# A change to a kernel

A Trainium2 kernel in raw Bass. Each change is traced through the code before it is run; then its result is given, and at the end why.

## The inputs

From the reference program:

~~~python
D_MODEL = 1024
BATCH = 1
SEQ = 512
DEPTH = 2
N_MEM = 256
EPS = 1e-6
POOL_WINDOWS = (2, 4, 8, 16)
POOL_MAX_W = max(POOL_WINDOWS)
POOL_GROUPS = len(POOL_WINDOWS)
POOL_WIDTH = D_MODEL // 2
POOL_GROUP_DIM = POOL_WIDTH // POOL_GROUPS
SGU_WIDTH = D_MODEL // 2
SGU_GROUPS = 4
SGU_GROUP_DIM = SGU_WIDTH // SGU_GROUPS
SGU_CHUNK = 128
EVEN_IN = POOL_WIDTH + 2 * SGU_WIDTH
DIL_HEADS = 8
DIL_HEAD_DIM = 64
DIL_WIDTH = DIL_HEADS * DIL_HEAD_DIM
DIL_PAIRS = ((128, 1), (512, 4), (2048, 16))
DIL_BLOCK = 128
ROPE_THETA = 500000.0
ROPE_DIM = DIL_HEAD_DIM // 4
RET_HEADS = 4
RET_HEAD_DIM = 128
RET_WIDTH = RET_HEADS * RET_HEAD_DIM
RET_CHUNK = 128
RET_THETA = 10000.0
ODD_SIZES = (DIL_WIDTH, DIL_WIDTH, DIL_WIDTH, RET_WIDTH, RET_WIDTH, RET_WIDTH, RET_WIDTH)
ODD_IN = sum(ODD_SIZES)
XATTN_HEADS = 4
XATTN_HEAD_DIM = D_MODEL // XATTN_HEADS
D_FF = -(-8 * D_MODEL // (3 * 256)) * 256
N_EVEN = (DEPTH + 1) // 2
N_ODD = DEPTH // 2
_drawn_inputs = setup_inputs
def setup_inputs(seed: int = 0) -> dict:
    key = jax.random.key(seed)
    ks = iter(jax.random.split(key, 32))
    f32 = jnp.float32
    def normal(shape, fan_in):
        return jax.random.normal(next(ks), shape, f32) * (fan_in ** -0.5)
    def gain(shape):
        return 1.0 + 0.02 * jax.random.normal(next(ks), shape, f32)
    return {
        "x": jax.random.normal(next(ks), (BATCH, SEQ, D_MODEL), f32),
        "mem": jax.random.normal(next(ks), (BATCH, N_MEM, D_MODEL), f32),
        "even_mix_norm": gain((N_EVEN, D_MODEL)),
        "even_w_in": normal((N_EVEN, D_MODEL, EVEN_IN), D_MODEL),
        "pool_w": normal((N_EVEN, POOL_GROUPS, POOL_GROUP_DIM, POOL_GROUP_DIM), POOL_GROUP_DIM),
        "pool_scale": gain((N_EVEN, POOL_WIDTH)),
        "sgu_norm": gain((N_EVEN, SGU_WIDTH)),
        "sgu_w": normal((N_EVEN, SGU_GROUPS, SGU_CHUNK, SGU_CHUNK), SGU_CHUNK),
        "sgu_b": gain((N_EVEN, SGU_GROUPS, SGU_CHUNK)),
        "even_w_out": normal((N_EVEN, POOL_WIDTH + SGU_WIDTH, D_MODEL), POOL_WIDTH + SGU_WIDTH),
        "odd_mix_norm": gain((N_ODD, D_MODEL)),
        "odd_w_in": normal((N_ODD, D_MODEL, ODD_IN), D_MODEL),
        "odd_w_out": normal((N_ODD, DIL_WIDTH + RET_WIDTH, D_MODEL), DIL_WIDTH + RET_WIDTH),
        "xattn_norm": gain((DEPTH, D_MODEL)),
        "mem_norm": gain((DEPTH, D_MODEL)),
        "xattn_wq": normal((DEPTH, D_MODEL, D_MODEL), D_MODEL),
        "xattn_wkv": normal((DEPTH, D_MODEL, 2 * D_MODEL), D_MODEL),
        "xattn_wo": normal((DEPTH, D_MODEL, D_MODEL), D_MODEL),
        "ffn_norm": gain((DEPTH, D_MODEL)),
        "ffn_w_gate_up": normal((DEPTH, D_MODEL, 2 * D_FF), D_MODEL),
        "ffn_w_down": normal((DEPTH, D_FF, D_MODEL), D_FF),
        "final_norm": gain((D_MODEL,)),
    }
def setup_inputs(seed=0):
    import zlib
    import numpy as np
    out = dict(_drawn_inputs(seed))
    spreads = {}
    factors = {'even_mix_norm': 3.057,
     'pool_scale': 4.463,
     'sgu_norm': 8.0,
     'sgu_b': 6.559,
     'odd_mix_norm': 4.555,
     'xattn_norm': 8.0,
     'mem_norm': 8.0,
     'ffn_norm': 3.24,
     'final_norm': 2.754}
    for name, (base, spread) in spreads.items():
        noise = np.random.default_rng([zlib.crc32(name.encode()), seed]).standard_normal(out[name].shape)
        drawn = base * np.exp(spread * noise) if base else spread * noise
        out[name] = __import__('jax').numpy.asarray(drawn.astype(out[name].dtype))
    for name, factor in factors.items():
        out[name] = (out[name] * factor).astype(out[name].dtype)
    return out
~~~

## The kernel

This version passes the check below. Parts that the changes do not touch are left out, as marked.

~~~python
from contextlib import ExitStack
import numpy as np
import concourse.bass as bass
from concourse import mybir
F32 = mybir.dt.float32
F32R = mybir.dt.float32r
ACT = mybir.ActivationFunctionType
ALU = mybir.AluOpType
AX = mybir.AxisListType
P = 128
D = 1024
S = 512
M = 256
KT = D // P
# ... lines 15 to 19 left out
LAYERS = 2
RING = 4
# ... lines 22 to 31 left out
PLAIN = 4
PAIRS = FT - PLAIN
# ... lines 34 to 38 left out
FOLDS = KT // 2
# ... lines 40 to 44 left out
PLAIN_K = 16
# ... lines 46 to 55 left out
A_DN, A_F = 2 * PLAIN, 2 * PLAIN + KT
# ... lines 57 to 60 left out
STEP_B = {1: 0, 7: 1, 6: 2, 2: 3, 4: 4, 5: 5, 3: 6}
# ... lines 62 to 74 left out
TURNED = 5
X_ORDER = (("xs", 0), ("xs", 1), ("xt", 0), ("xs", 2), ("xt", 1), ("xs", 3), ("xt", 2), ("xt", 3))
def aux_plan():
    who, at = [], {}
    def add(name, s):
        at[name] = len(who)
# ... lines 81 to 83 left out
    for layer in range(LAYERS):
# ... lines 85 to 116 left out
def program(nc, d):
    who, aux_at = aux_plan()
    with ExitStack() as ctx:
        def sem(name):
            return ctx.enter_context(nc.semaphore(name))
        def fixed(name, shape, dt=F32):
            return ctx.enter_context(nc.sbuf_tensor(name, shape, dt))
        base = (nc.sbuf_base + 31) // 32 * 32
        fixed("arena", [P, 136 * 256])
        def at(name, kib, shape, dt=F32):
            return nc.alloc_sbuf_tensor_at(name, shape, dt, offset=int(base + kib * 1024))
        act_f = at("act_f", 0, [P, FT, S])
# ... lines 129 to 134 stand in the diff
        t_lo = at("t_lo", 32, [P, 3, UW], F32R)
        t_last = at("t_last", 40, [P, UW])
        t_hi = at("t_hi", 44, [P, 3, UW], F32R)
        un = at("un", 12, [P, KT, S])
        uf_hi = at("uf_hi", 32, [P, KT, S], F32R)
        uf_lo = at("uf_lo", 48, [P, KT, S], F32R)
        s_f = [at(f"s_f{e}", 68 - 12 * e, [P, 3, S]) for e in range(2)]
        s_lo = [at(f"s_lo{e}", 68 - 12 * e, [P, 3, S], F32R) for e in range(2)]
        s_hi = [at(f"s_hi{e}", 74 - 12 * e, [P, 3, S], F32R) for e in range(2)]
        b_hi = at("b_hi", 80, [P, 7, 4, S // 2], F32R)
# ... lines 145 to 193 left out
        hT = fixed("hT", [P, KT, S])
# ... lines 195 to 198 left out
        tmp = fixed("tmp", [P, 4, S])
        copy_1, copy_u, copy_7 = tmp[:, 2, 0:S // 2], tmp[:, 2, S // 2:S], tmp[:, 3, 0:S // 2]
# ... lines 201 to 207 left out
        rstd_row = fixed("rstd_row", [P, S])
# ... lines 209 to 239 left out
        acc_drained = sem("acc_drained")
# ... lines 241 to 304 left out
        fold_done = sem("fold_done")
        fcopied = sem("fcopied")
        fquarter_ready = sem("fquarter_ready")
        fold_added = sem("fold_added")
# ... lines 309 to 314 left out
        dve_step = sem("dve_step")
# ... lines 316 to 332 left out
        def slot_free(eng, n, i=None):
            ends, count = used[n]
            eng.wait_ge(fold_done if ends == "fold" else product_done if ends is None else acc_done if ends else unit_used,
# ... lines 336 to 367 left out
        def quarter_at(layer, q, c):
            order = (11, 21, 22) if q % PAIRS < PAIRS - 1 else (11, 22, 21)
            return 3 * (PAIRS * layer + q) + order.index(c) + 1
# ... lines 371 to 385 left out
        def b_raw(m):
            if m in (1, 2, 3):
                return un[:, 0 if m == 1 else 4:4 if m == 1 else 8, half(0 if m < 3 else 1)]
            return b_f[:, STEP_B[m], :, :]
        def half(e):
            return slice(e * (S // 2), (e + 1) * (S // 2))
        def act_hi_tiles(k, n=1):
            return act_hi[:, k - PLAIN_K:k - PLAIN_K + n, :]
        def order_of(layer, i):
            return LAST_ORDER if (layer, i) == (LAYERS - 1, FOLDS - 1) else FOLD_ORDER
        def fold_at(layer, i, m):
            return 7 * (FOLDS * layer + i) + order_of(layer, i).index(m) + 1
        def fold_copy_at(layer, i, m):
            return 3 * (FOLDS * layer + i) + {1: 1, 7: 2, 6: 3}[m]
        def fold_quarter_at(layer, i, c):
            order = (11, 21, 22) if (layer, i) == (LAYERS - 1, FOLDS - 1) else (11, 22, 21)
            return 3 * (FOLDS * layer + i) + order.index(c) + 1
        def folded(layer, i):
            return 3 * (FOLDS * layer + i + 1)
        short = {F_UNIT[layer] + F_DN + j for layer in range(LAYERS) for j in range(KT)}
        def unit_cols(n):
            return slice(0, DFF - 2 * UW if n in short else UW)
        def plain_unit(layer, j):
            return F_UNIT[layer] + F_DN + j
        def fold_unit(layer, i, m=1):
            return F_UNIT[layer] + F_FOLD + 4 * i + FOLD_UNIT[m]
        def fold_number(layer, i):
            return FOLDS * layer + i
        def fold_sums_at(layer, i, m):
            return 3 * fold_number(layer, i) + {6: 1, 5: 2, 3: 3}[m]
        def fold_bank(layer, i, m):
            e = {2: 2, 4: 1, 7: 1}.get(m, 0)
# ... lines 418 to 425 stand in the diff
            if m in (7, 5, 6):
                return fb_f[:, (7, 5, 6).index(m), :, :]
            k, c = fold_half(m)
            return act_f[:, k, c]
        def fold_high(m):
            if m in (7, 5, 6):
                return fb_hi[:, (7, 5, 6).index(m), :, :]
            k, c = fold_half(m)
            return fold_hi[:, k, c]
        def fold_low(m):
            if m in (7, 5, 6):
                return fb_lo[:, (7, 5, 6).index(m), :, :]
            k, c = fold_half(m)
            return act_lo[:, k, c]
        used, mid = [], [0]
        def rows_used(t, tiles, per=1):
            for j in range(tiles):
                for e in range(per):
                    mid[0] += e < per - 1
                    used.append((e == per - 1, t + j + 1 if e == per - 1 else mid[0]))
        def cols_used(t, tiles):
            for q in range(4):
                mid[0] += q < 3
                used.append((q == 3, t + tiles if q == 3 else mid[0]))
# ... lines 450 to 459 left out
        for layer in range(LAYERS):
# ... lines 461 to 481 left out
            rows_used(F_ACC[layer] + A_DN, KT)
            for i in range(FOLDS):
                for m in FOLD_UNIT:
                    used.append(("fold", fold_at(layer, i, m)))
# ... lines 486 to 489 left out
        def _(sp):
# ... lines 491 to 511 left out
            parts = [(out_f0[:, 0:4, :], 1, 0), (out_f0[:, 4:8, :], 2, 4), (out_f1[:, 0:2, :], 3, 8), (out_f1[:, 2:3, :], 4, 10)]
# ... lines 513 to 523 left out
        def _(act):
            def split(n, i=None):
# ... lines 526 to 532 left out
                act.activation(w_hi[:, s, c], raw[:, s, c], ACT.Copy).then_inc(hi_ready, 1)
            def residual(norm, j, gcol, t):
                act.wait_ge(acc_drained, t + 1)
                dst = sqsum[:, :] if j == 0 else tmp[:, j % 2, :]
                if j >= 3:
                    act.wait_ge(sq_added, (KT - 1) * (norm - 1) + j - 2)
                act.activation(dst, hT[:, j, :], ACT.Square).then_inc(sq_ready, 1)
                if gcol is not None:
                    dst = uf_hi if norm in (2, 5) else u_hi
# ... lines 542 to 550 left out
            def kv_hi_parts(layer, n):
                for o in kv_split_due(layer, n):
                    j = kv_tile_of(layer, o)
                    act.wait_ge(acc_drained, KV_ACC[layer] + o + 1)
                    act.activation(kv_tile(j, xk_hi, xv_hi), kv_tile(j, xk, xv), ACT.Copy).then_inc(kvhi_ready, 1)
            def y_hi_part(j, src, scale=1.0):
                act.activation(y_hi[:, j, :], src, ACT.Copy, scale=scale).then_inc(part_hi, 1)
# ... lines 558 to 561 left out
            def half_split(j, e):
                c = slice(e * (UW // 2), (e + 1) * (UW // 2))
                act.wait_ge(raw_in[j] if e else first_in[j], 16)
                act.activation(w_hi[:, j, c], raw[:, j, c], ACT.Copy).then_inc(hi_ready if e else first_hi, 1)
# ... lines 566 to 579 left out
            for j in range(KT):
# ... lines 581 to 594 left out
                if j >= 4:
                    q = j - 4
                    act.dma_start(hT[:, 2 * q:2 * q + 2, :], d["x_t"][:, 2 * q:2 * q + 2, :]).then_inc(x_in[q], 16)
# ... lines 598 to 620 left out
            for t in range(TT):
                act.wait_ge(acc_drained, a0 + A_V + t + 1)
# ... lines 623 to 630 left out
            for g in range(4):
                split(u0 + g + 8 + LEAD)
                act.wait_ge(acc_drained, a0 + A_U + g + 1)
# ... lines 634 to 647 left out
            def cross_attention(layer):
# ... lines 649 to 657 left out
                def turned(h):
                    for k in range(MT):
                        t = aux_at["xt", layer, h] + k
                        act.wait_ge(aux_done, t + 1)
                        act.activation(xpt_hi[:, h % 2, k, :], auxs[t % 4][:, :], ACT.Copy).then_inc(pthi_ready, 1)
                def parts(h):
# ... lines 664 to 667 left out
                def q_hi_part(j):
                    act.wait_ge(acc_drained, a0 + A_Q + j + 1)
                    act.activation(y_hi[:, j, :], xq[:, j, :], ACT.Copy).then_inc(qhi_ready, 1)
# ... lines 671 to 690 left out
            def ffn(layer):
# ... lines 692 to 700 left out
                def b_hi_part(m):
# ... lines 702 to 705 left out
                    act.activation(b_hi[:, STEP_B[m], :, :], b_raw(m), ACT.Copy).then_inc(bhi_ready, 1)
                def pair_hi(q):
# ... lines 708 to 712 left out
                    act.activation(pair_cols(w_hi, layer, q), pair_cols(raw, layer, q), ACT.Copy).then_inc(hi_ready, 2)
                def sum_hi(q):
                    act.wait_ge(s_ready, PAIRS * layer + q + 1)
                    act.activation(s_hi[q % 2][:, :, :], s_f[q % 2][:, :, :], ACT.Copy).then_inc(shi_ready, 1)
                def copy_product(q, m):
# ... lines 718 to 720 left out
                    dst, src = {1: (copy_1, region_a(q)), 6: (copy_u, region_a(q)), 7: (copy_7, region_e(q))}[m]
                    act.activation(dst, src, ACT.Copy).then_inc(copied, 1)
                def gate_first(q):
                    act.wait_ge(quarter_ready, quarter_at(layer, q, 11))
                    act.activation(tmp[:, 0, half(0)], tmp[:, 0, half(0)], ACT.Silu).then_inc(gate_ready, 1)
# ... lines 726 to 728 left out
                def gate_second(q):
                    act.wait_ge(product_done, product_at(layer, q, 3))
                    act.activation(tmp[:, 0, half(1)], region_a(q), ACT.Silu).then_inc(gate_ready, 1)
                def act_hi_part(c):
# ... lines 733 to 736 left out
                    act.activation(act_hi_tiles(2 * c, 2), act_f[:, 2 * c:2 * c + 2, :], ACT.Copy).then_inc(ahi_ready, 1)
                def fold_b_hi(m):
# ... lines 739 to 743 left out
                    act.activation(fold_high(m), fold_raw(m), ACT.Copy).then_inc(fbhi_ready, 1)
                def fold_hi_part(i, m):
# ... lines 746 to 750 left out
                    act.activation(w_hi[:, n % RING, :], raw[:, n % RING, :], ACT.Copy).then_inc(hi_ready, 1)
                def fold_sum_hi(i, m):
                    if i:
                        act.wait_ge(fold_done, fold_at(layer, i - 1, m))
                    else:
                        act.wait_ge(acc_done, a0 + A_DN + KT)
                    if m == 5:
                        act.wait_ge(pre_in, 32 * (fold_number(layer, i) + 1))
                    else:
                        act.wait_ge(lo_ready, fold_unit(layer, i, 1 if m == 6 else 4) + 1)
                    src = {6: t_mid, 5: t_pre, 3: t_last[:, :]}[m]
                    act.activation(t_hi[:, FOLD_SUM[m], :], src, ACT.Copy).then_inc(fshi_ready, 1)
                def fold_copy(i, m):
                    act.wait_ge(fold_done, fold_at(layer, i, m))
                    if i:
# ... lines 766 to 773 stand in the diff
                    if j >= 3:
                        act.wait_ge(sq_added, (KT - 1) * (norm - 1) + j - 2)
                    act.activation(sqsum[:, :] if j == 0 else tmp[:, j % 2, :], hT[:, j, :], ACT.Square).then_inc(sq_ready, 1)
                def next_hi(j):
                    if j == 0:
                        act.wait_ge(fold_done, fold_at(layer, FOLDS - 1, 5))
                    act.activation(u_hi[:, j, :], hT[:, j, :], ACT.Copy, scale=vecs[:, C_ODD + j:C_ODD + j + 1])\
                        .then_inc(uhi_ready, 1)
                for f in range(PLAIN):
                    n = u0 + 2 * f
                    for e in range(2):
# ... lines 785 to 788 left out
                        if (e == 1) == (f == 0):
                            act.wait_ge(acc_drained, a0 + 2 * f + 1)
# ... lines 791 to 805 left out
                for q in range(PAIRS):
                    last = q == PAIRS - 1
# ... lines 808 to 810 left out
                    if not last:
# ... lines 812 to 817 left out
                    if not last:
# ... lines 819 to 821 left out
                    elif not last:
# ... lines 823 to 847 left out
                for i in range(FOLDS):
                    last = i == FOLDS - 1
# ... lines 850 to 886 left out
            def last_square(j, e, added):
                act.wait_ge(fold_added, folded(LAYERS - 1, FOLDS - 2) + added)
                act.wait_ge(sq_added, (KT - 1) * 5 + KT - 3)
                act.activation(tmp[:, j % 2, half(e)], hT[:, j, half(e)], ACT.Square).then_inc(sq_ready, 1)
# ... lines 891 to 899 left out
            def odd_mixer():
# ... lines 901 to 908 left out
                def partners(r, t, far):
                    act.wait_ge(acc_drained, t + 1)
# ... lines 911 to 916 left out
                def dil_hi_part(r):
                    act.wait_ge(rot_ready, r + 1)
                    act.activation(dil_parts(r)[0][:, r % 4, :], turned_d[:, r % 3, :], ACT.Copy).then_inc(dhi_ready, 1)
# ... lines 920 to 926 left out
                def turned(h):
                    for e, (o, w) in enumerate(((0, 512), (512, 512), (1024, 256))):
                        t = aux_at["dt", h] + e
                        act.wait_ge(aux_done, t + 1)
                        act.activation(dpt[:, h % 2, o:o + w], auxs[t % 4][:, 0:w], ACT.Copy).then_inc(aux_free_a, 1)
# ... lines 932 to 940 left out
                def side(place):
# ... lines 942 to 944 left out
                    else:
                        act.wait_ge(acc_drained, a0 + B_D + c + 1)
# ... lines 947 to 984 left out
                def head_scale(h):
# ... lines 986 to 991 left out
                    ins.then_inc(acc_drained, 1)
# ... lines 993 to 1011 left out
        def _(pool):
# ... lines 1013 to 1017 left out
            def power(dst, src, n):
                pool.tensor_tensor(dst, src, mexp[:, 0:n], ALU.pow).then_inc(rstd_ready, 1)
# ... lines 1020 to 1059 left out
            for g, win in enumerate(WINDOWS):
                pool.wait_ge(acc_drained, MIX_ACC[0] + A_A + g + 1)
# ... lines 1062 to 1068 left out
                while width < win:
                    last = 2 * width == win
                    if last and g >= 1:
                        pool.wait_ge(d_ready, g)
                    dst = wsum[:, 2 if last else buf, :]
                    lo = 2 * width - 1
# ... lines 1075 to 1083 left out
            for layer in range(LAYERS):
                if layer:
                    norm_power(3)
                    for r in range(16):
                        dst = rot_tile(r)
                        pool.wait_ge(rot_half, r + 1)
                        pool.tensor_tensor(dst, dst, tmp[:, 2 + r % 2, :], ALU.add).then_inc(rot_ready, 1)
# ... lines 1091 to 1102 left out
        def _(dve):
            chain = [0]
            def step(ins):
                chain[0] += 1
                ins.then_inc(dve_step, 1)
                return chain[0]
# ... lines 1109 to 1118 left out
            def u_lo_part(norm, j, gcol):
                hi, lo = (uf_hi, uf_lo) if norm in (2, 5) else (u_hi, u_lo)
# ... lines 1121 to 1132 left out
            def mean_to_var(norm):
# ... lines 1134 to 1136 left out
                dve.wait_ge(dve_step, n)
# ... lines 1138 to 1160 left out
            def out_tile(j):
                k = aux_at["out"] + j
                if j == 0:
                    dve.wait_ge(fin_in, 16)
                    dve.wait_ge(fold_done, fold_at(1, FOLDS - 1, 7))
# ... lines 1166 to 1174 left out
            def last_scaled(e, tiles):
                k = aux_at["row", 6, e]
                dve.wait_ge(aux_done, k + 1)
                for j in tiles:
                    dst = out_f1[:, j - TURNED, :] if e else out_f0[:, j, :]
# ... lines 1180 to 1183 left out
            def residual_phase(layer, norm, a0, u0, per, gcol, with_mem=False):
                for j in range(KT):
# ... lines 1186 to 1188 left out
                    dve.tensor_tensor(hT[:, j, :], hT[:, j, :], acc(a0 + j)[:, :], ALU.add).then_inc(acc_drained, 1)
# ... lines 1190 to 1196 left out
            def kv_drain(layer, o):
# ... lines 1198 to 1205 left out
                ins.then_inc(acc_drained, 1)
            def kv_lo_parts(layer, n):
                for o in kv_split_due(layer, n):
                    j = kv_tile_of(layer, o)
                    dve.wait_ge(kvhi_ready, A_KV * layer + o + 1)
                    dve.tensor_tensor(kv_tile(j, xk_lo, xv_lo), kv_tile(j, xk, xv),
                                      kv_tile(j, xk_hi, xv_hi).bitcast(F32), ALU.subtract).then_inc(kvlo_ready, 1)
# ... lines 1213 to 1266 left out
            def pooled(g):
# ... lines 1268 to 1272 left out
                dve.wait_ge(dve_step, n1)
# ... lines 1274 to 1293 left out
            for g in range(4):
                t = a0 + A_POOL + g
                y_lo_part(g, acc(t)[:, :], g + 1, acc_drained, scale=vecs[:, C_PS + g:C_PS + g + 1])
            for g in range(4):
# ... lines 1298 to 1301 left out
                dve.tensor_tensor(tmp[:, g % 2, :].rearrange("p (n t) -> p n t", n=TT),
                                  acc(t)[:, :].rearrange("p (n t) -> p n t", n=TT),
                                  sgu_b[:, g:g + 1, :].broadcast_to([P, TT, P]), ALU.add).then_inc(acc_drained, 1)
                dve.wait_ge(acc_drained, t + 1)
# ... lines 1306 to 1311 left out
            def cross_attention(layer):
# ... lines 1313 to 1334 left out
                def turned(h):
                    for k in range(MT):
                        t = aux_at["xt", layer, h] + k
                        dve.wait_ge(pthi_ready, MT * (X_H * layer + h) + k + 1)
                        dve.tensor_tensor(xpt_lo[:, h % 2, k, :], auxs[t % 4][:, :],
                                          xpt_hi[:, h % 2, k, :].bitcast(F32), ALU.subtract).then_inc(aux_free_v, 1)
# ... lines 1341 to 1347 left out
                def normalise(h):
                    dve.wait_ge(aux_free_a, freed_a(aux_at["xs", layer, h] + 1))
                    n = step(dve.reciprocal(pinv[:, h % 2, :], psums[:, h % 2, :]))
                    dve.wait_ge(dve_step, n)
# ... lines 1352 to 1355 left out
                def parts(h):
                    for e in range(2):
                        t = a0 + A_XO + 2 * h + e
                        y_lo_part(2 * h + e, acc(t)[:, :], PHX[layer] + 2 * h + e + 1, acc_drained)
# ... lines 1360 to 1387 left out
            def ffn(layer):
# ... lines 1389 to 1413 left out
                def b_lo_part(m):
                    dve.wait_ge(bhi_ready, 7 * layer + STEP_B[m] + 1)
                    dve.tensor_tensor(b_lo[:, STEP_B[m], :, :], b_raw(m), b_hi[:, STEP_B[m], :, :].bitcast(F32),
                                      ALU.subtract).then_inc(blo_ready, 1)
                def first_sums(q):
# ... lines 1419 to 1427 left out
                    dve.wait_ge(dve_step, i)
                    return step(dve.tensor_tensor(sums[:, 1, :], sums[:, 0, :], raw[:, x, 0:512], ALU.add))
                def last_sum(q, i):
# ... lines 1431 to 1433 left out
                    dve.wait_ge(dve_step, i)
                    dve.tensor_tensor(sums[:, 2, :], sums[:, 1, :], raw[:, n % RING, 512:1024], ALU.add).then_inc(s_ready, 1)
                def pair_lo(q):
                    dve.wait_ge(hi_ready, pair_unit(layer, q) + 2)
                    dve.tensor_tensor(pair_cols(w_lo, layer, q), pair_cols(raw, layer, q),
                                      pair_cols(w_hi, layer, q).bitcast(F32), ALU.subtract).then_inc(lo_ready, 2)
                def sum_lo(q):
                    dve.wait_ge(shi_ready, PAIRS * layer + q + 1)
                    dve.tensor_tensor(s_lo[q % 2][:, :, :], s_f[q % 2][:, :, :], s_hi[q % 2][:, :, :].bitcast(F32),
                                      ALU.subtract).then_inc(slo_ready, 1)
                def quarter(q, c):
                    f = PLAIN + 2 * (q // 2) + c // 20
                    dst = (act_f[:, f, :] if q % 2 else tmp[:, c // 20, :])[:, half(1 if c == 22 else 0)]
# ... lines 1447 to 1453 left out
                    part, copy = {11: (region_c(q), copy_1), 21: (region_e(q), copy_u), 22: (region_a(q), copy_7)}[c]
                    dve.tensor_tensor(dst, part, copy, ALU.add).then_inc(quarter_ready, 1)
# ... lines 1456 to 1467 left out
                def up_second(q):
# ... lines 1469 to 1471 left out
                    dve.tensor_tensor(act_f[:, f, half(1)], region_a(q), tmp[:, 0, half(1)], ALU.mult).then_inc(up_ready, 1)
                def act_lo_part(c):
                    dve.wait_ge(ahi_ready, len(ACT_ORDER) * layer + ACT_ORDER.index(c) + 1)
                    dve.tensor_tensor(act_lo[:, 2 * c:2 * c + 2, :], act_f[:, 2 * c:2 * c + 2, :],
                                      act_hi_tiles(2 * c, 2).bitcast(F32), ALU.subtract).then_inc(act_ready, 1)
                def fold_b_sum(m):
                    b11, b12, b21, b22 = [act_f[:, KT * r:KT * r + KT, half(c)] for r in range(2) for c in range(2)]
                    if m == 7:
                        dve.wait_ge(product_done, product_at(layer, PAIRS - 1, 3))
                        dve.wait_ge(up_ready, third_at(layer, PAIRS - 1, 3))
                        ins = dve.tensor_tensor(fold_raw(7), b22, b12, ALU.subtract)
                    elif m == 5:
                        ins = dve.tensor_tensor(fold_raw(5), b11, b12, ALU.subtract)
                    elif m == 6:
                        dve.wait_ge(fb_ready, 4 * layer + 2)
                        ins = dve.scalar_tensor_tensor(out=fold_raw(6), in0=fold_raw(5), scalar=-1.0, in1=b22, op0=ALU.mult,
                                                       op1=ALU.subtract)
                    else:
                        dve.wait_ge(fb_ready, 4 * layer + 3)
                        ins = dve.scalar_tensor_tensor(out=fold_raw(4), in0=fold_raw(6), scalar=-1.0, in1=b21, op0=ALU.mult,
                                                       op1=ALU.subtract)
                    ins.then_inc(fb_ready, 1)
                def fold_b_lo(m):
                    dve.wait_ge(fb_ready, 4 * layer + 4)
                    dve.wait_ge(fbhi_ready, 7 * layer + FOLD_B.index(m) + 1)
                    hi = fold_high(m).bitcast(F32)
                    dve.tensor_tensor(fold_low(m), fold_raw(m), hi, ALU.subtract).then_inc(fblo_ready, 1)
                def fold_lo_part(i, m, ready=0):
                    n = fold_unit(layer, i, m)
                    dve.wait_ge(hi_ready, n + 1)
                    ins = dve.tensor_tensor(w_lo[:, n % RING, :], raw[:, n % RING, :], w_hi[:, n % RING, :].bitcast(F32),
                                            ALU.subtract)
# ... lines 1504 to 1510 left out
                def fold_last(i):
                    if i:
                        dve.wait_ge(fold_done, fold_at(layer, i - 1, 3))
                    else:
                        dve.wait_ge(acc_done, a0 + A_DN + KT)
                    dve.wait_ge(lo_ready, fold_unit(layer, i, 1) + 1)
                    dve.tensor_tensor(t_last[:, :], t_mid, raw[:, fold_unit(layer, i, 2) % RING, :], ALU.add)                        .then_inc(lo_ready, 2)
                def fold_sum_lo(i, m):
                    dve.wait_ge(fshi_ready, fold_sums_at(layer, i, m))
                    src = {6: t_mid, 5: t_pre, 3: t_last[:, :]}[m]
                    dve.tensor_tensor(t_lo[:, FOLD_SUM[m], :], src, t_hi[:, FOLD_SUM[m], :].bitcast(F32), ALU.subtract)\
                        .then_inc(fslo_ready, 1)
                def fold_quarter(i, c):
                    norm = 3 * layer + 3
                    m, of = {11: (2, 1), 21: (4, 6), 22: (5, 7)}[c]
                    if c == 11:
                        if i:
                            dve.wait_ge(sq_added, (KT - 1) * (norm - 1) + 2 * i - 1)
                            dve.wait_ge(fold_added, folded(layer, i - 1))
                        else:
# ... lines 1531 to 1560 stand in the diff
                    dve.tensor_tensor(hT[:, j, :], hT[:, j, :], acc(t)[:, :], ALU.add).then_inc(acc_drained, 1)
                for f in range(PLAIN):
                    n, t = u0 + 2 * f, a0 + 2 * f
                    if n + LEAD < u0 + 2 * PLAIN:
                        split(n + LEAD)
                    if f == 0:
                        mean_to_var(norm)
                        split(n + 1 + LEAD)
# ... lines 1569 to 1582 left out
                    dve.tensor_tensor(tmp[:, f % 2, :], acc(t)[:, :], rstd_row[:, :], ALU.mult).then_inc(acc_drained, 1)
# ... lines 1584 to 1596 left out
                    dve.tensor_tensor(act_f[:, f, :], acc(t + 1)[:, :], rstd_row[:, :], ALU.mult)                        .then_inc(acc_drained, 1)
# ... lines 1598 to 1601 left out
                    dve.wait_ge(acc_drained, t + 2)
                    dve.tensor_tensor(act_f[:, f, :], act_f[:, f, :], tmp[:, f % 2, :], ALU.mult)                        .then_inc(prod_ready, 1)
                for q in range(PAIRS):
                    last = q == PAIRS - 1
                    if q and q % 2 == 0:
                        up_second(q - 1)
                    if last:
# ... lines 1609 to 1683 left out
                for i in range(1, FOLDS):
                    last = i == FOLDS - 1
# ... lines 1686 to 1741 left out
            def odd_mixer():
                a0, u0 = MIX_ACC[1], MIX_UNIT[1]
                def rotate(r):
                    dst = rot_tile(r)
# ... lines 1746 to 1752 left out
                def dil_lo_part(r):
                    dve.wait_ge(dhi_ready, r + 1)
                    hi, lo = dil_parts(r)
# ... lines 1756 to 1772 left out
                def normalise(h):
                    dve.wait_ge(exp_ready, 4 * h + 4)
                    n = step(dve.reciprocal(pinv[:, h % 2, :], psums[:, h % 2, :]))
                    dve.wait_ge(dve_step, n)
# ... lines 1777 to 1787 left out
                def carried(h):
# ... lines 1789 to 1792 left out
                    for c in (1, 2):
                        dve.wait_ge(dve_step, n)
# ... lines 1795 to 1843 left out
                for p in range(DIL_H // 2):
# ... lines 1845 to 1853 left out
                    y_lo_part(p, acc(t)[:, :], PHM1 + p + 1, acc_drained)
# ... lines 1855 to 1868 left out
                def head_stats(h):
# ... lines 1870 to 1873 left out
                    dve.wait_ge(dve_step, n)
                    for i in range(TT):
                        n = step(dve.bn_aggr(mv[:, h, i, :], stats[:, i, :]))
                    dve.wait_ge(dve_step, n)
# ... lines 1878 to 1915 left out
        def _(pe):
# ... lines 1917 to 1920 left out
            def acc_free(t, i=None):
                if t >= 4:
                    pe.wait_ge(acc_drained, lin(t - 3, i, 4))
            def weights_in(n, i=None):
                pe.wait_ge(lo_ready, lin(n + 1, i, RING))
            def rows_unit(n, t, x_h, x_l, i=None, before=None, k0=0, kn=KT, last=True):
# ... lines 1927 to 1937 left out
                ins.then_inc(acc_done if last else unit_used, 1)
# ... lines 1939 to 2058 left out
            for j in range(3):
                out_unit(u0 + U_OUT0, a0 + A_OUT0, j, 0, KT // 2,
                         before=(lambda k: pe.wait_ge(acc_drained, a0 + A_POOL + k + 1)) if j == 0 else None)
            out_proj(u0 + U_OUT0, a0 + A_OUT0, lambda k: pe.wait_ge(y_ready, k - 3))
            def cross_attention(layer):
# ... lines 2064 to 2117 left out
                for j in range(KT):
                    rows_unit(u0 + KT + j, a0 + A_O + j, y_hi, y_lo,
                              before=(lambda k: pe.wait_ge(acc_drained, a0 + A_XO + k + 1)) if j == 0 else None)
            def turn_out(j):
                k = aux_at["out"] + j
                aux_free(pe, k)
                pe.wait_ge(fold_added, folded(1, FOLDS - 2))
# ... lines 2125 to 2143 left out
            def first_half_sum():
# ... lines 2145 to 2149 left out
                last_sum(0, tmp[:, 1, :], last=True).then_inc(aux_done, 1)
            def second_half_sum():
                pe.wait_ge(sq_ready, 8 * 5 + KT + 2)
                last_sum(1, tmp[:, 0, :], last=True).then_inc(aux_done, 1)
                last_row(1)
            def ffn(layer):
                norm = 3 * layer + 2
                u0, a0 = F_UNIT[layer], F_ACC[layer]
                def product(q, m):
                    half_unit, sums = {1: 0, 2: 1, 4: 2, 7: 3}, {5: 0, 6: 1, 3: 2}
                    if m in half_unit:
                        n, c = pair_unit(layer, q) + half_unit[m] // 2, half_unit[m] % 2 * 512
                        hi, lo = [w[:, n % RING, c:c + 512] for w in (w_hi, w_lo)]
                    else:
                        hi, lo = [w[q % 2][:, sums[m], :] for w in (s_hi, s_lo)]
# ... lines 2165 to 2169 left out
                    if m in (1, 7):
                        if q < 2:
                            pe.wait_ge(acc_drained, a0 + 2 * PLAIN - 3 + 2 * q + m // 7)
# ... lines 2173 to 2185 left out
                    for k in range(4):
                        w = slice(k * P, (k + 1) * P)
                        x_h, x_l = b_hi[:, STEP_B[m], k, :], b_lo[:, STEP_B[m], k, :]
                        pe.matmul(out, hi[:, w], x_h, start=(k == 0 and m in (1, 2, 7)), stop=False, skip_group_check=True)
                        pe.matmul(out, hi[:, w], x_l, start=False, stop=False, skip_group_check=True)
                        ins = pe.matmul(out, lo[:, w], x_h, start=False, stop=(k == 3), skip_group_check=True)
# ... lines 2192 to 2201 left out
                for q, m in pair_steps():
                    product(q, m)
                def fold(i, m, at_k=None):
                    if m in FOLD_UNIT:
                        n = fold_unit(layer, i, m)
                        pe.wait_ge(lo_ready, n + 1)
                        hi, lo = [w[:, n % RING, :] for w in (w_hi, w_lo)]
# ... lines 2209 to 2215 stand in the diff
                        pe.wait_ge(acc_drained, a0 + A_DN + {1: 5, 7: 6, 2: 7}[m])
                    if m == 1:
                        if i >= 2:
                            pe.wait_ge(fold_added, folded(layer, i - 2))
                        elif (i + layer) % 2:
                            pe.wait_ge(quarter_ready, quarters_at(layer, PAIRS - 1))
                    if m == 6:
                        pe.wait_ge(fcopied, fold_copy_at(layer, i, 1))
                    if m == 4:
                        pe.wait_ge(fcopied, fold_copy_at(layer, i, 7))
                    if m == 5:
                        pe.wait_ge(fcopied, fold_copy_at(layer, i, 6))
                    alone = (layer, i) == (LAYERS - 1, FOLDS - 1)
                    if m == 3 and alone:
                        pe.wait_ge(acc_drained, a0 + A_DN + KT)
                    elif m == 3:
# ... lines 2232 to 2242 stand in the diff
                def down_part(j, k0, k1):
                    t, n = a0 + A_DN + j, plain_unit(layer, j)
                    s = n % RING
                    if k0 == PLAIN_K:
                        if j in (0, 2):
                            q = PAIRS - 2 + j // 2
                            pe.wait_ge(quarter_ready, quarters_at(layer, q))
# ... lines 2250 to 2252 left out
                    for k in range(k0, k1):
                        if j == 0:
                            pe.wait_ge(act_ready, len(ACT_ORDER) * layer + ACT_ORDER.index(k // 2) + 1)
                        w = slice((k - PLAIN_K) * P, (k - PLAIN_K + 1) * P)
                        ins = three(accs[t % 4][:, :], w_hi[:, s, w], w_lo[:, s, w], act_hi_tiles(k)[:, 0, :],
                                    act_lo[:, k, :], k == PLAIN_K, k == FT - 1)
                    if k1 == FT:
                        ins.then_inc(acc_done, 1)
                for j in range(2):
                    down_part(j, PLAIN_K, FT - 2)
                for j in range(2):
                    down_part(j, FT - 2, FT)
                for j in range(2, KT):
                    down_part(j, PLAIN_K, FT)
                for i in range(FOLDS):
                    if (layer, i) == (LAYERS - 1, FOLDS - 1):
# ... lines 2269 to 2271 left out
                if layer == LAYERS - 1:
                    i = FOLDS - 1
# ... lines 2274 to 2292 left out
            def odd_mixer():
# ... lines 2294 to 2410 left out
                def ret_turn(h):
                    t = aux_at["rt", h]
                    aux_free(pe, t)
                    pe.wait_ge(acc_drained, a0 + B_R + h + 1)
# ... lines 2415 to 2467 left out
def weight_units(w):
# ... lines 2469 to 2480 left out
    def put_kv(layer):
        parts = (rows(w["xattn_wkv"][layer][:, 0:D]), cols(w["xattn_wkv"][layer][:, D:]))
        for part in parts if layer else parts[::-1]:
            put(part)
    for layer in range(LAYERS):
# ... lines 2486 to 2514 left out
def kernel(**inputs):
# ... lines 2516 to 2540 left out
    parts, half, turned = r.results[0]["out_h"], S // 2, TURNED * P
# ... lines 2542 to 2548 left out
~~~

## The check

Each version is built for the chip and then run in the instruction-level simulator with its race detector on. The run must end, and the outputs must be finite and agree with the reference within bounds. A version can fail by a data race, a semaphore race, a deadlock, NaN or inf, wrong values, a read of memory that it has not written, or a refusal by the build. The simulator fills memory that was never written with NaN and refuses most reads of bytes that still belong to an earlier tile.

## Change 1, to the kernel above

~~~diff
--- before.py
+++ after.py
@@ -129,6 +129,8 @@
         act_lo = at("act_lo", 0, [P, FT, S], F32R)
         act_hi = at("act_hi", 44, [P, FT - PLAIN_K, S], F32R)
         fold_hi = at("fold_hi", 56, [P, PLAIN_K, S], F32R)
+        fold_both = at("fold_both", 0, [P, 2, 56 * 256], F32R)
+        fb_both = at("fb_both", 88, [P, 2, 3, KT, S // 2], F32R)
         fb_f = at("fb_f", 88, [P, 3, KT, S // 2])
         fb_lo = at("fb_lo", 88, [P, 3, KT, S // 2], F32R)
         fb_hi = at("fb_hi", 112, [P, 3, KT, S // 2], F32R)
@@ -418,8 +420,15 @@
             if m == 3 and (layer, i) == (LAYERS - 1, FOLDS - 1):
                 e = 3
             return auxs[e] if (i + layer) % 2 else accs[(F_ACC[layer] + A_DN + e) % 4]
-        def fold_part(layer, i, m):
-            return fold_bank(layer, i, m)[:, 0:S // 2]
+        def fold_part(layer, i, m, e):
+            return fold_bank(layer, i, m)[:, half(e)]
+        def fold_moving(m, k):
+            if m in (7, 5, 6):
+                return fb_both[:, :, (7, 5, 6).index(m), k, :]
+            c = (k + (0 if m in (1, 4) else KT)) * S + (S // 2 if m in (3, 4) else 0)
+            return fold_both[:, :, c:c + S // 2]
+        def fold_tmp(layer, i, c):
+            return tmp[:, 2 if c == 22 and (layer, i) == (LAYERS - 1, FOLDS - 1) else 0 if c in (11, 21) else 1, :]
         def fold_half(m):
             return slice(0 if m in (1, 4) else KT, KT if m in (1, 4) else 2 * KT), half(1 if m in (3, 4) else 0)
         def fold_raw(m):
@@ -766,8 +775,8 @@
                         act.wait_ge(fquarter_ready, fold_quarter_at(layer, i - 1, {1: 11, 6: 21, 7: 22}[m]))
                     else:
                         act.wait_ge(quarter_ready, quarters_at(layer, PAIRS - 1))
-                    dst = {1: copy_1, 6: copy_u, 7: copy_7}[m]
-                    act.activation(dst, fold_part(layer, i, m), ACT.Copy).then_inc(fcopied, 1)
+                    dst = {1: tmp[:, 2, :], 6: tmp[:, 3, :], 7: rstd_row[:, :]}[m]
+                    act.activation(dst, fold_bank(layer, i, m)[:, :], ACT.Copy).then_inc(fcopied, 1)
                 def down_square(j):
                     norm = 3 * layer + 3
                     act.wait_ge(fold_added, folded(layer, j // 2))
@@ -1531,30 +1540,32 @@
                             dve.wait_ge(up_ready, third_at(layer, PAIRS - 1, 3))
                     dve.wait_ge(fold_done, fold_at(layer, i, m))
                     dve.wait_ge(fcopied, fold_copy_at(layer, i, of))
-                    copy = {11: copy_1, 21: copy_u, 22: copy_7}[c]
-                    dve.tensor_tensor(tmp[:, c // 20, half(1 if c == 22 else 0)], fold_part(layer, i, m), copy, ALU.add)\
+                    copy = {11: tmp[:, 2, :], 21: tmp[:, 3, :], 22: rstd_row[:, :]}[c]
+                    dve.tensor_tensor(fold_tmp(layer, i, c), fold_bank(layer, i, m)[:, :], copy, ALU.add)\
                         .then_inc(fquarter_ready, 1)
                 def fold_add(i, c):
-                    j = 2 * i + c // 20
-                    e = slice(0, S) if c == 20 else half(c % 10 - 1)
-                    if c == 32:
-                        j, e = 2 * i, half(1)
-                        dve.wait_ge(fold_done, fold_at(layer, i, 5))
-                        ins = dve.tensor_tensor(hT[:, j, e], hT[:, j, e], fold_part(layer, i, 5), ALU.add)
-                    elif c == 12:
-                        if (layer, i) == (LAYERS - 1, FOLDS - 1):
+                    j = 2 * i + (c in (20, 21, 22))
+                    e = slice(0, S) if c == 20 else half(0 if c in (11, 21) else 1)
+                    out, op = hT[:, j, e], ALU.add
+                    if c in (12, 32):
+                        if (layer, i) == (LAYERS - 1, FOLDS - 1) and c == 12:
                             dve.wait_ge(fold_added, folded(layer, i - 1) + 4)
-                        dve.wait_ge(fold_done, fold_at(layer, i, 3))
-                        ins = dve.tensor_tensor(hT[:, j, e], hT[:, j, e], fold_part(layer, i, 3), ALU.add)
-                    elif c == 11:
-                        dve.wait_ge(fquarter_ready, fold_quarter_at(layer, i, 11))
-                        dve.wait_ge(acc_drained, a0 + A_DN + KT)
-                        ins = dve.tensor_tensor(hT[:, j, e], hT[:, j, e], tmp[:, 0, e], ALU.add)
+                        m = 3 if c == 12 else 5
+                        dve.wait_ge(fold_done, fold_at(layer, i, m))
+                        parts = [fold_part(layer, i, m, h) for h in range(2)]
+                    elif c == 20:
+                        dve.wait_ge(fquarter_ready, fold_quarter_at(layer, i, 21))
+                        out, op = out.rearrange("p (a t) -> p a t", a=2), ALU.subtract
+                        parts = [tmp[:, 0:2, half(h)] for h in range(2)]
                     else:
-                        last = c if c != 20 else 21
-                        dve.wait_ge(fquarter_ready, fold_quarter_at(layer, i, last))
-                        ins = dve.tensor_tensor(hT[:, j, e], hT[:, j, e], tmp[:, 1, e], ALU.subtract)
-                    ins.then_inc(fold_added, 1)
+                        dve.wait_ge(fquarter_ready, fold_quarter_at(layer, i, c))
+                        op = ALU.add if c == 11 else ALU.subtract
+                        if c == 11:
+                            dve.wait_ge(acc_drained, a0 + A_DN + KT)
+                        parts = [fold_tmp(layer, i, c)[:, half(h)] for h in range(2)]
+                    k = step(dve.tensor_tensor(out, out, parts[0], op))
+                    dve.wait_ge(dve_step, k)
+                    dve.tensor_tensor(out, out, parts[1], op).then_inc(fold_added, 1)
                 def down_tile(j):
                     t = a0 + A_DN + j
                     dve.wait_ge(acc_done, t + 1)
@@ -2209,7 +2220,7 @@
                     else:
                         pe.wait_ge(fslo_ready, fold_sums_at(layer, i, m))
                         hi, lo = [w[:, FOLD_SUM[m], :] for w in (t_hi, t_lo)]
-                    out = fold_part(layer, i, m)
+                    out = fold_bank(layer, i, m)
                     if i == 0:
                         pe.wait_ge(fblo_ready, 7 * layer + FOLD_ORDER.index(m) + 1)
                     if m in (1, 7, 2) and i < 2 and (i + layer) % 2 == 0:
@@ -2232,11 +2243,10 @@
                         pe.wait_ge(fquarter_ready, fold_quarter_at(layer, i, 22))
                     for k in range(KT):
                         w = slice(k * P, (k + 1) * P)
-                        x_h, x_l = fold_high(m)[:, k, :], fold_low(m)[:, k, :]
-                        pe.matmul(out, hi[:, w], x_h, start=(k == 0 and (m in (1, 2, 7) or m == 3 and alone)), stop=False,
-                                  skip_group_check=True)
-                        pe.matmul(out, hi[:, w], x_l, start=False, stop=False, skip_group_check=True)
-                        ins = pe.matmul(out, lo[:, w], x_h, start=False, stop=(k == KT - 1), skip_group_check=True)
+                        pe.matmul(out[:, :], hi[:, w], fold_moving(m, k), start=(k == 0 and (m in (1, 2, 7) or m == 3 and alone)),
+                                  stop=False, skip_group_check=True)
+                        ins = pe.matmul(out[:, half(1)], lo[:, w], fold_high(m)[:, k, :], start=False, stop=(k == KT - 1),
+                                        skip_group_check=True)
                         if at_k is not None:
                             at_k(k)
                     ins.then_inc(fold_done, 1)
~~~

### Trace

1. Diff, in order.
- New aliases: `fold_both` at 0 KiB, [P,2,14336] F32R; `fb_both` at 88 KiB, [P,2,3,8,256].
- `fold_part` gains a half index. New helpers `fold_moving` and `fold_tmp`.
- `fold_copy` now copies a whole 512-column bank into `tmp[:,2,:]`, `tmp[:,3,:]` or `rstd_row`.
- `fold_quarter` adds whole banks into `fold_tmp`.
- `fold_add` becomes two chained adds or subtracts through `dve_step`.
- PE `fold`: `out` is the whole bank. Three matmuls per k become two, the first with a [P,2,256] moving operand.

2. Do the aliases land on the right bytes? One plane of `fold_both` is 56*256*4 = 56 KiB. Plane 0 starts at 0, where `act_lo` is; plane 1 starts at 56, where `fold_hi` is. `act_lo` is 22*2 = 44 KiB, `fold_hi` is 32 KiB (56 to 88). For k = 7, m = 3: c = 15*512+256 = 7936, ending at 8192, within both tensors. m = 1 and 4 use tiles 0..7, the others 8..15; m = 3 and 4 use the second half. That equals `fold_half`. In `fb_both` a plane is 3*8*256*4 = 24 KiB, so planes sit at 88 (`fb_lo`) and 112 (`fb_hi`), ending at 136, the arena's end. All match. The plane steps are 14336 and 6144 elements, under the 32768 that the Trainium skill's SBUF page reports as failing code generation.

3. Is the arithmetic kept? Plane order is low, high. The first matmul gives columns 0:256 = hi*x_l and 256:512 = hi*x_h. The second adds lo*x_h to `out[:, half(1)]`. The sum of halves is the old three-term product. The start matmul covers all 512 columns before the half write, so the second matmul accumulates. Steps 6, 4, 5, 3 accumulate on both halves with `start=False`, except the lone m = 3, which starts its own bank. Width 512 fp32 is 2 KiB, one bank, as the PSUM page of the Trainium skill allows. Output is 2-D and moving is 3-D with equal counts, 512; no printed line states a build rule against it.

4. Does anyone hold the other half of a fold bank? accs at i = 0 of layer 0: m = 1, 7, 2 wait for `acc_drained` 5, 6, 7 past `A_DN`, which releases whole tiles 4, 5, 6. auxs at layer 1, i = 0: m = 1 waits on the last `quarter_ready`. The `fblo_ready` wait also needs `fold_b_lo`, which waits `fb_ready` 4*layer+4, after `fold_b_sum(7)` waited for the last `up_ready`. Readers of either half of the pair regions are therefore done. At i >= 2, `fold_added` at `folded(layer, i-2)` comes from the second op of each add, so both half reads are over. Within a fold, 6, 4 and 5 wait for the copies of 1, 7 and 6, and m = 3 for quarter 22; the lone m = 3 has bank 3. No read overlaps an accumulation.

5. Copy destinations. At i = 0 ACT waits for all pair quarters, after the old `copy_1`, `copy_u`, `copy_7` and the plain tiles' `rstd_row` reads on the DVE queue. At i >= 1 each copy waits for the previous fold's quarter that read it: 11 for `tmp[:,2]`, 21 for `tmp[:,3]`, 22 for `rstd_row`. In layer 0 the next `rstd_row` value needs sums over every tile, hence every `fold_added`, hence the last quarter 22. In layer 1 the first half's final norm runs while quarter 22 may be pending. Whether that path stores into `rstd_row` is in left-out lines; the visible `last_scaled` takes its row from the aux bank.

6. `fold_tmp`, ordinary fold: 11 and 21 both go to `tmp[:,0,:]`, 22 to `tmp[:,1,:]`. Order is (11, 22, 21). Does 21 overwrite 11 before its add? That needs `fold_add(i, 11)` ahead of `fold_quarter(i, 21)` on DVE; both are on one strict FIFO queue, and the calls are left out. `fold_add(20)` waits for quarter number 3, covering 21 and 22, and subtracts tmp0 from half 0 and tmp1 from half 1 through `a=2`: correct signs and places. The next quarter 11 waits `folded(layer, i-1)` and `sq_added` 2i-1 into the norm: for i = 1 that is 1, square 1 consumed; for i = 3 it is 5. `down_square(j)` waits all three adds of fold j//2. Closed except for the unseen call order.

7. Last fold, layer 1, i = 3. Quarter order (11, 21, 22); five adds. Squares go to `tmp[:, j%2, half(e)]`. Quarter 22 is moved to `tmp[:,2,:]`, whose copy 1 was read by quarter 11 earlier on the same queue. Quarter 21 writes all of `tmp[:,0,:]`, where square (6,0) goes. If `last_square(6, 0, added)` is called with a count reached before add 21, ACT and DVE collide there. The count is an argument in left-out lines; with a count after add 21 it is ordered. The square (7,0) in tmp1 meets no new writer. This is the sharpest open place.

8. `fold_add` chains. Op 1 writes `out`, increments `dve_step`; DVE waits for that count; op 2 reads `out`. This meets the Vector page's warning that a same-engine read after write needs a semaphore. Only the DVE's `step` raises `dve_step`, so each wait has one source. `fold_add(12)` in the last fold still waits for four adds, covering 32 on the same hT half. Counts per fold stay 3, or 5 in the last, since op 1 does not touch `fold_added`.

9. Operands: each DVE op has at most one PSUM input (bank part, with hT or a copy from SBUF); outputs are fp32 in SBUF. ACT reads 512 fp32 from one bank. Legal.

10. Weighing: addresses, sums, banks and semaphores agree. The riskiest new access is quarter 21's full write of `tmp[:,0,:]` in the last fold; its order with square (6,0) is not printed. Ordinary folds are closed by the `fold_added` and `sq_added` waits at quarter 11. No printed line proves a fault, and the special case for 22 fits a layout made around the squares. The forecast is a pass, with a data race as the main alternative.

Verdict before the run: it passes the check (chance of passing: 66 in 100).

### Result

The version read memory that it had not written, or went out of bounds.

~~~text
RuntimeError: Attempt to read data for sbuf tensor fold_both_53 (id: 11) accessed memory that's potentially conflicting with
  - act_lo_50 (line 127, 
~~~

## Trying a fix

The message, cut after `(line 127, `, says that a read through `fold_both_53` met bytes that belong to `act_lo_50`; line 127 is the allocation inside `at`. DVE writes the low parts in `fold_b_lo` through `fold_low(m)`, which returns `act_lo[:, k, c]`. The PE then reads those bytes through `fold_moving`, a line of the change. Step 2 shows that the addresses agree, but the simulator also keeps the tensor that wrote the bytes. Plane 1, written as `fold_hi`, and both planes of `fb_both`, written as `fb_lo` and `fb_hi`, have the same slip. Writers and readers must name one tensor. Only the joint tensors can give both planes in one operand, so `fold_high` and `fold_low` have to return their slices. A fourth dimension on `fold_both` makes these plain tile slices.

~~~diff
--- before.py
+++ after.py
@@ -130,5 +130,5 @@
         act_hi = at("act_hi", 44, [P, FT - PLAIN_K, S], F32R)
         fold_hi = at("fold_hi", 56, [P, PLAIN_K, S], F32R)
-        fold_both = at("fold_both", 0, [P, 2, 56 * 256], F32R)
+        fold_both = at("fold_both", 0, [P, 2, 56 * 256 // S, S], F32R)
         fb_both = at("fb_both", 88, [P, 2, 3, KT, S // 2], F32R)
         fb_f = at("fb_f", 88, [P, 3, KT, S // 2])
@@ -426,6 +426,5 @@
             if m in (7, 5, 6):
                 return fb_both[:, :, (7, 5, 6).index(m), k, :]
-            c = (k + (0 if m in (1, 4) else KT)) * S + (S // 2 if m in (3, 4) else 0)
-            return fold_both[:, :, c:c + S // 2]
+            return fold_both[:, :, k + (0 if m in (1, 4) else KT), half(1 if m in (3, 4) else 0)]
         def fold_tmp(layer, i, c):
             return tmp[:, 2 if c == 22 and (layer, i) == (LAYERS - 1, FOLDS - 1) else 0 if c in (11, 21) else 1, :]
@@ -439,12 +438,12 @@
         def fold_high(m):
             if m in (7, 5, 6):
-                return fb_hi[:, (7, 5, 6).index(m), :, :]
+                return fb_both[:, 1, (7, 5, 6).index(m), :, :]
             k, c = fold_half(m)
-            return fold_hi[:, k, c]
+            return fold_both[:, 1, k, c]
         def fold_low(m):
             if m in (7, 5, 6):
-                return fb_lo[:, (7, 5, 6).index(m), :, :]
+                return fb_both[:, 0, (7, 5, 6).index(m), :, :]
             k, c = fold_half(m)
-            return act_lo[:, k, c]
+            return fold_both[:, 0, k, c]
         used, mid = [], [0]
         def rows_used(t, tiles, per=1):
~~~

Every printed write and read of the fold operands now goes through `fold_both` or `fb_both`, at unchanged addresses, and no semaphore or count moves. Tiles 16 and up stay with `act_lo` and `act_hi`, whose printed writers and readers match. The in-place step from `act_f` or `fb_f` keeps its order. The remaining risks are a left-out line that names an old alias, and a race in the last fold between quarter 21 on `tmp[:, 0, :]` and square (6,0), which the early stop could hide. A pass is more likely than not. Chance of passing: 77 in 100.

The patched version failed with a data race.

~~~text
RaceCondition: Single-core race (core 0)
WRITE(tmp) without proper synchronization with prior op READ(tmp) which is DVE instruction #504, but this WRITE is only synchronized with DVE instructions through #503.
Prior Instruction I-3889 : DVE TensorTensor wait:S[dve_step]>=47 out=[dt.float32@hT_set:[[4096, 128], [1, 256]]] in=[dt.float32@hT_set:[[4096, 128], [1, 256]], dt.float32@tmp_set+256:[[2048, 128], [1, 256]]] op=AluOpType.add  update:S[fold_added]++1
Current Instruction I-3907 : DVE TensorTensor wait:S[fcopied]>=3 out=[dt.float32@tmp_set:[[2048, 128], [1, 512]]] in=[dt.float32@acc1_set:[[512, 128], [1, 512]], dt.float32@tmp_set+1536:[[2048, 128], [1, 512]]] op=AluOpType.add  update:S[fquarter_ready]++1
~~~

### A second try, on top of the first

The first fault is gone; its early stop hid a race. The READ, DVE #504 (I-3889), is the second op of `fold_add(i, 11)`: it takes 256 columns at `tmp_set+256`, half 1 of `tmp[:, 0, :]`. The WRITE, I-3907, waits `fcopied` >= 3 and reads `tmp_set+1536`, the copy of m = 6. It is quarter 21, which fills the same tile but is ordered only through #503. The change's `fold_tmp` gives 11 and 21 one tile; before, 21 went to `tmp[:, 1, :]`. Step 6 relied on queue order, which is too weak. Quarter 21 must wait for add 11, the fold's first `fold_added`. In the last fold, step 7's open place is likely the same slip against square (6,0); there tile 1 is free, because 22 uses tile 2 and quarter 11 has awaited square 5.

~~~diff
--- before.py
+++ after.py
@@ -428,5 +428,6 @@
             return fold_both[:, :, k + (0 if m in (1, 4) else KT), half(1 if m in (3, 4) else 0)]
         def fold_tmp(layer, i, c):
-            return tmp[:, 2 if c == 22 and (layer, i) == (LAYERS - 1, FOLDS - 1) else 0 if c in (11, 21) else 1, :]
+            alone = (layer, i) == (LAYERS - 1, FOLDS - 1)
+            return tmp[:, ({11: 0, 21: 1, 22: 2} if alone else {11: 0, 21: 0, 22: 1})[c], :]
         def fold_half(m):
             return slice(0 if m in (1, 4) else KT, KT if m in (1, 4) else 2 * KT), half(1 if m in (3, 4) else 0)
@@ -1540,4 +1541,6 @@
                     dve.wait_ge(fold_done, fold_at(layer, i, m))
                     dve.wait_ge(fcopied, fold_copy_at(layer, i, of))
+                    if c == 21 and (layer, i) != (LAYERS - 1, FOLDS - 1):
+                        dve.wait_ge(fold_added, folded(layer, i - 1) + 1)
                     copy = {11: tmp[:, 2, :], 21: tmp[:, 3, :], 22: rstd_row[:, :]}[c]
                     dve.tensor_tensor(fold_tmp(layer, i, c), fold_bank(layer, i, m)[:, :], copy, ALU.add)\
~~~

The wait asks for one add past the previous folds, which only add 11's second op should supply, and the trace of the race shows it ahead of quarter 21 on the queue. In the last fold, quarter 21 returns to tile 1, ahead of square (7,0). The risks are a fold whose left-out call order puts quarter 21 before add 11, which would now deadlock, and a left-out use of `rstd_row` or `tmp[:, 2, :]` near the end. Chance of passing: 73 in 100.

The patched version passed the check.

The passing run confirms that the named race is gone: the new wait puts add 11's read of tile 0 before quarter 21's write. The patched version was not run on a chip. No run tested the last fold's move of 21 to `tmp[:, 1, :]` alone; that move guesses at left-out lines, as does calling add 11 the fold's first. The wait cures the race and keeps the whole change; quarter 21 gives up any overlap with add 11.

## Why change 1 failed

Two rules decide the case. The first comes from the check's text and the first message: the simulator keeps bytes with the tensor that wrote them and refuses most reads under another name. In the original kernel PE read through `fold_high` and `fold_low`, the writers' own names.

For this fault the repair only satisfies the checker. The planes begin exactly where the old tensors did, and PE still waits on `fblo_ready`, which follows the high part through `fbhi_ready`. The code therefore shows that a chip would read the same values; not run.

The second comes from the race report: for the two instructions that it names, a DVE write over columns that an earlier DVE instruction reads needs a wait or an explicit drain that covers that instruction, and queue order alone is refused. Before the change, 11 used the first half of `tmp[:, 0, :]` and 21 and 22 the two halves of `tmp[:, 1, :]`, so no quarter of a fold wrote columns that another's add still read. Nothing shown tells whether a chip would go wrong here.

The trace in hindsight. Step 2 asked "Do the aliases land on the right bytes?" and closed with "All match". The offsets were right, but it never asked under which name the bytes were written. The printed `return act_lo[:, k, c]` and `return fold_hi[:, k, c]`, beside `return fold_both[:, :, c:c + S // 2]`, showed a reader with no writer of its name. Step 10 then wrote "addresses, sums, banks and semaphores agree", which omits ownership, and "No printed line proves a fault", which was false: the lines just quoted, with the check's rule, showed it.

Step 6 saw that 11 and 21 share `tmp[:,0,:]` and let "one strict FIFO queue" settle it, although step 8 asked for a semaphore between two DVE operations on one tile. The question it left open, the order of the calls, was not the fault: add 11 did come first, and the race stood all the same. The printed `fold_quarter` waited on no `fold_added` of its own fold. Step 10's "Ordinary folds are closed by the `fold_added` and `sq_added` waits at quarter 11" was therefore false too: those waits cover earlier folds and squares, and the reported race lies inside an ordinary fold, the first of layer 0.

Step 7's open place, quarter 21 of the last fold against square (6,0), is not in the patched version, where 21 goes to `tmp[:, 1, :]` in that fold. Whether the failing version would race there was not run.

To carry over. When a change makes a read go through an overlapping alias, check that the writers were moved to the alias's name as well, since this simulator refuses most reads under another name even where the bytes and the semaphores are right; and when it gives two results one buffer, look for a wait or an explicit drain that covers the first one's last reader, even when both are on the DVE.
